# A change to a kernel

A Trainium2 kernel in Tile for eight cores. Each change is traced through the code before it is run; then its result is given, and at the end why.

## The inputs

From the reference program:

~~~python
D_MODEL = 2048
BATCH = 1
SEQ = 512
DEPTH = 1
HEAD_DIM = 128
D_MIX = D_MODEL
D_CONV = D_MIX // 4
D_FOX = (3 * D_MIX) // 8
D_NSA = D_MIX - D_CONV - D_FOX
H_FOX = D_FOX // HEAD_DIM
H_NSA = D_NSA // HEAD_DIM
NSA_KV_HEADS = 2
NSA_GROUP = H_NSA // NSA_KV_HEADS
NSA_KV_DIM = NSA_KV_HEADS * HEAD_DIM
CONV_WIDTH = 3
Q_BLOCK = 128
CMP_LEN = 32
CMP_STRIDE = 16
CMP_HIDDEN = 256
SEL_LEN = 64
SEL_TOPK = 16
WINDOW = 512
REL_BUCKETS = 32
REL_MAX_DIST = 128
NORM_EPS = 1e-6
NEG_BIG = -1e30
FORCED_SCORE = 1e4
N_IN = 4 * D_CONV + 4 * D_FOX + H_FOX + 2 * D_NSA + 6 * NSA_KV_DIM + 3 * H_NSA
kernel_name = "hybrid_conv_fox_nsa_trunk"
_drawn_inputs = setup_float32
def setup_float32(seed: int = 0) -> dict:
    key = jax.random.key(0)
    ks = jax.random.split(key, 18)
    f32 = jnp.float32
    def nrm(k, shape, sc):
        return jax.random.normal(k, shape, f32) * sc
    flat_cmp = CMP_LEN * HEAD_DIM
    return {
        'x': nrm(ks[0], (BATCH, SEQ, D_MODEL), 1.0),
        'c': nrm(ks[1], (BATCH, D_MODEL), 1.0),
        'w_ada': nrm(ks[2], (DEPTH, D_MODEL, 3 * D_MODEL), 0.5 * D_MODEL ** -0.5),
        'b_ada': nrm(ks[3], (DEPTH, 3 * D_MODEL), 0.02),
        'pre_norm': 1.0 + nrm(ks[4], (DEPTH, D_MODEL), 0.05),
        'post_norm': 1.0 + nrm(ks[5], (DEPTH, D_MODEL), 0.05),
        'w_in': nrm(ks[6], (DEPTH, D_MODEL, N_IN), D_MODEL ** -0.5),
        'b_forget': jax.random.uniform(ks[7], (DEPTH, H_FOX), f32, 1.0, 4.0),
        'conv_w': nrm(ks[8], (DEPTH, CONV_WIDTH, D_CONV), CONV_WIDTH ** -0.5),
        'cmp_pe_k': nrm(ks[9], (DEPTH, CMP_LEN, HEAD_DIM), 0.5),
        'cmp_w1_k': nrm(ks[10], (DEPTH, flat_cmp, CMP_HIDDEN), flat_cmp ** -0.5),
        'cmp_w2_k': nrm(ks[11], (DEPTH, CMP_HIDDEN, HEAD_DIM), 2.0 * CMP_HIDDEN ** -0.5),
        'cmp_pe_v': nrm(ks[12], (DEPTH, CMP_LEN, HEAD_DIM), 0.5),
        'cmp_w1_v': nrm(ks[13], (DEPTH, flat_cmp, CMP_HIDDEN), flat_cmp ** -0.5),
        'cmp_w2_v': nrm(ks[14], (DEPTH, CMP_HIDDEN, HEAD_DIM), 2.0 * CMP_HIDDEN ** -0.5),
        'w_out': nrm(ks[15], (DEPTH, D_MIX, D_MODEL), D_MIX ** -0.5),
        'rel_bias': nrm(ks[16], (REL_BUCKETS, H_NSA), 0.5),
    }
def setup_float32(seed=0):
    import zlib
    import numpy as np
    out = dict(_drawn_inputs(seed))
    spreads = {}
    factors = {'post_norm': 3.658, 'cmp_pe_k': 3.112}
    for name, (base, spread) in spreads.items():
        noise = np.random.default_rng([zlib.crc32(name.encode()), seed]).standard_normal(out[name].shape)
        drawn = base * np.exp(spread * noise) if base else spread * noise
        out[name] = __import__('jax').numpy.asarray(drawn.astype(out[name].dtype))
    for name, factor in factors.items():
        out[name] = (out[name] * factor).astype(out[name].dtype)
    return out
def setup_inputs():
    return {k: jnp.asarray(v).astype(jnp.bfloat16) for k, v in setup_float32(0).items()}
~~~

## The kernel

This version passes the check below.

~~~python
import math
import numpy as np
import concourse.bass as bass
from concourse import mybir
F32 = mybir.dt.float32
BF = mybir.dt.bfloat16
AF = mybir.ActivationFunctionType
OP = mybir.AluOpType
AX = mybir.AxisListType
GROUP = [list(range(8))]
NEG = -1.0e30
SCALE = 128 ** -0.5
def input_shard_spec():
    c8 = ("core_a", "core_b", "hbm")
    return {
        "w_out": (None, None, c8),
        "cmp_w1_k": (None, None, ("core_b", "hbm")),
        "cmp_w1_v": (None, None, ("core_b", "hbm")),
    }
def _bucket(n):
    n = np.maximum(n, 0)
    nf = np.maximum(n, 16).astype(np.float32)
    large = 16 + (np.log(nf / np.float32(16)).astype(np.float32) / np.float32(math.log(8.0))
                  * np.float32(16)).astype(np.int32)
    return np.where(n < 16, n, np.minimum(large, 31))
def _tables():
    import ml_dtypes
    bf = ml_dtypes.bfloat16
    m = np.arange(1024)
    dist = 511 - m
    onehot = np.zeros((33, 1024), np.float32)
    b = np.where(dist >= 0, _bucket(dist), 32)
    onehot[b, m] = 1.0
    rev = np.eye(32)[::-1]
    def put(blocks):
        t = np.zeros((128, 128))
        for src, dst in blocks:
            t[32 * src:32 * src + 32, 32 * dst:32 * dst + 32] = rev
        return t
    t0 = put([(3, j) for j in range(4)])
    t1 = put([(3, 0), (3, 1)])
    for j in range(4):
        for base in (0, 32, 64):
            t0[base + j, 32 * j:32 * j + 32] = 1.0
            if j < 2:
                t1[base + 4 + j, 32 * j:32 * j + 32] = 1.0
    t2 = put([(0, 0), (0, 1), (1, 2), (1, 3)])
    t3 = put([(2, 0), (2, 1), (3, 2), (3, 3)])
    ty0 = put([(0, 2), (0, 3)])
    ty5 = put([(1, 0), (1, 1)])
    cx = put([(j, j) for j in range(4)])
    cy = put([(0, 0), (1, 1)])
    tabs = np.concatenate([t0, t1, t2, t3, ty0, ty5, cx, cy], axis=1)
    isv = np.array([[0, 0, 0], [0, 0, 0], [1, 1, 1], [1, 1, 1],
                    [0, 0, 0], [0, 0, 0], [1, 1, 0], [0, 1, 1]], np.float32)
    rows = np.arange(64)
    percore = np.zeros((8, 128, 7), np.float32)
    for r in range(8):
        q = np.where(rows < 32, 32 * r + rows, 256 + 32 * r + rows - 32)
        percore[r, 0:64, 3] = q >= 31
    percore[:, :, 0:3] = isv[:, None, :]
    percore[:, :, 4:7] = 1.0 - isv[:, None, :]
    return onehot.astype(bf), np.eye(128).astype(bf), tabs.astype(bf), percore
def kernel(tc, ins, outs):
    nc = tc.nc
    out = outs[0]
    x = ins["x"][0]
    w_in = ins["w_in"][0]
    w_ada = ins["w_ada"][0]
    onehot_d, ident_d, tabs_d, percore_d = [nc.inline_tensor(t, name=f"tab{i}") for i, t in enumerate(_tables())]
    def after(inst, other):
        tc.add_manual_dep(inst.ins, other.ins.name,
                          mybir.DependencyInfo(mybir.DependencyClass.Sync, mybir.DependencyReason.DATA),
                          reason="dma order")
        return inst
    with (
        tc.sbuf_pool(name="const", bufs=1) as cp,
        tc.psum_pool(name="psum", bufs=1) as pp,
        tc.sbuf_pool(name="work", bufs=2) as wp,
        tc.manual_schedule(),
    ):
        def ct(shape, dt, name, tag=None):
            return cp.tile(shape, dt, name=name, tag=tag or name)
        def mm(shape, dt, name):
            return pp.tile(shape, dt, name=name, tag="mm", bufs=3)
        def ps(shape, dt, name):
            return pp.tile(shape, dt, name=name, tag="s", bufs=3)
        def pt(shape, dt, name):
            return pp.tile(shape, dt, name=name, tag="pt", bufs=2)
        modall = ct([128, 8, 4], F32, "modall")
        xnT = ct([128, 16, 8, 64], BF, "xnT")
        wfg = ct([128, 8, 48], BF, "wfg")
        kvall = ct([128, 8, 3, 512], BF, "kvall")
        fall = ct([6, 2, 8, 32], F32, "fall")
        hidall = ct([64, 8, 62], BF, "hidall")
        qz = ct([128, 8, 192], BF, "qz")
        cv = ct([128, 8, 136], BF, "cv")
        yall = [ct([128, 16, 8, 32], BF, f"yall{i}") for i in range(2)]
        ssall = [ct([128, 9, 2], F32, f"ssall{i}") for i in range(2)]
        fin = [ct([128, 2, 8, 256], BF, f"fin{i}") for i in range(2)]
        dests = [modall, xnT, wfg, kvall, fall, hidall, qz, cv, *yall, *ssall, *fin]
        w_v = w_in.rearrange("(k p) c -> p k c", p=128)
        wada_v = w_ada.rearrange("(k p) (s c) -> p k s c", p=128, s=3)
        with tc.collective(replica_groups=GROUP, shared_outs=[d[:] for d in dests], sems=28) as cc:
            sems = iter(cc.sems)
            def send(dst, src, pat, rearr=False):
                s = next(sems)
                kw = {"rearrange": pat} if rearr else {"repeat": pat}
                inc = cc.remote_dma_broadcast_einops(dst, src, remote_sem=s, **kw)
                cc.wait_inc(s, inc, acquire=[dst])
            ident = ct([128, 128], BF, "ident")
            nc.scalar.dma_start(out=ident[:], in_=ident_d[:, :])
            c16 = ct([16, 128], BF, "c16")
            nc.scalar.dma_start(out=c16[:], in_=ins["c"][0].rearrange("(k p) -> k p", p=128))
            rel = ct([33, 7], BF, "rel")
            nc.vector.memset(rel[:], 0.0)
            nc.vector.memset(rel[32:33, :], NEG)
            nc.scalar.dma_start(out=rel[0:32, 0:6], in_=ins["rel_bias"][:, :])
            pid = nc.partition_id()
            xo = ct([64, 2048], BF, "xo", "t3")
            nc.sync.dma_start(out=xo[:], in_=x[bass.ds(pid * 64, 64), :])
            wada = ct([128, 16, 2, 256], BF, "wada", "big")
            wkv = ct([128, 16, 384], BF, "wkv", "t5")
            off_kv = pid * 384 + 2816 + (pid // 4) * 1542
            cuts = [0, 2, 6, 11, 16]
            def load_ada(q, s):
                nc.sync.dma_start(out=wada[:, 8 * q:8 * q + 8, s, :],
                                  in_=wada_v[:, 8 * q:8 * q + 8, s, bass.ds(pid * 256, 256)])
            def load_kv(q):
                k0, k1 = cuts[q], cuts[q + 1]
                return nc.sync.dma_start(out=wkv[:, k0:k1, :], in_=w_v[:, k0:k1, bass.ds(off_kv, 384)])
            small = ct([18, 128], BF, "small")
            load_ada(0, 0)
            for s in range(2):
                nc.sync.dma_start(out=small[2 * s:2 * s + 2, :],
                                  in_=ins["b_ada"][0, 2048 * s:2048 * s + 2048].rearrange("(r p) -> r p", p=128)[bass.ds(pid * 2, 2), :])
            load_ada(0, 1)
            nc.sync.dma_start(out=small[4:6, :], in_=ins["pre_norm"][0].rearrange("(r p) -> r p", p=128)[bass.ds(pid * 2, 2), :])
            nc.sync.dma_start(out=small[6:18, :], in_=ins["conv_w"][0].rearrange("j (k p) -> (j k) p", p=128))
            load_ada(1, 0)
            onehot = ct([33, 800], BF, "onehot")
            nc.sync.dma_start(out=onehot[:], in_=onehot_d[:, bass.ds(224 - pid * 32, 800)])
            load_ada(1, 1)
            load_kv(0)
            load_kv(1)
            warm = ct([1, 8], F32, "warm")
            nc.vector.memset(warm[:], 0.0)
            nc.scalar.activation(warm[:], warm[:], AF.Tanh)
            th = ct([16, 128], F32, "th")
            nc.scalar.activation(th[:], c16[:], AF.Tanh, scale=0.5)
            cs = ct([16, 128], BF, "cs")
            nc.vector.scalar_tensor_tensor(cs[:], th[:], 1.0, c16[:], OP.add, OP.mult)
            neghalf = ct([128, 4], F32, "neghalf")
            nc.gpsimd.memset(neghalf[:], -0.5)
            sq = ct([64, 2048], BF, "sq", "t2")
            ss = ct([64, 2], F32, "ss")
            nc.scalar.activation(sq[:, 0:1024], xo[:, 0:1024], AF.Square, accum_out=ss[:, 0:1])
            nc.vector.scalar_tensor_tensor(sq[:, 1024:2048], xo[:, 1024:2048], 1.0, xo[:, 1024:2048], OP.mult, OP.mult, accum_out=ss[:, 1:2])
            ms = ct([64, 1], F32, "ms")
            nc.vector.tensor_tensor(ms[:], ss[:, 0:1], ss[:, 1:2], OP.add)
            nc.vector.tensor_scalar(ms[:], ms[:], 1.0 / 2048, 1e-6, OP.mult, OP.add)
            rs = ct([64, 1], F32, "rs")
            nc.gpsimd.tensor_tensor(rs[:], ms[:], neghalf[0:64, 0:1], OP.pow)
            pct = pt([128, 16], BF, "pct")
            nc.tensor.transpose(pct[:], cs[:], ident[0:16, 0:16])
            cT = ct([128, 16], BF, "cT")
            nc.vector.tensor_scalar(cT[:], pct[:], 0.5, None, OP.mult)
            xn = ct([64, 2048], BF, "xn", "t4")
            xoT = ct([128, 16, 64], BF, "xoT")
            pxt = ps([128, 16, 64], BF, "pxt")
            for q in range(2):
                nc.vector.tensor_scalar(xn[:, 1024 * q:1024 * q + 1024], xo[:, 1024 * q:1024 * q + 1024], rs[:], None, OP.mult)
                for k in range(8 * q, 8 * q + 8):
                    nc.tensor.transpose(pxt[:, k, :], xn[:, k * 128:(k + 1) * 128], ident[0:64, 0:64])
            nc.scalar.copy(xoT[:, 0:8], pxt[:, 0:8])
            nc.scalar.copy(xoT[:, 8:16], pxt[:, 8:16])
            def send_x(q):
                k0, k1 = cuts[q], cuts[q + 1]
                send(xnT[:, k0:k1], xoT[:, k0:k1], "R p t f -> S p t R f")
            send_x(0)
            psm = pt([128, 18], BF, "psm")
            nc.tensor.transpose(psm[:], small[:], ident[0:18, 0:18])
            sc = ct([128, 18], F32, "sc")
            nc.vector.tensor_copy(sc[:], psm[:])
            cw = sc[:, 6:18].rearrange("p (j k) -> p j k", j=3)
            pmod = pt([128, 4], F32, "pmod")
            for q in range(2):
                for s in range(2):
                    for k in range(8 * q, 8 * q + 8):
                        for hf in range(2):
                            nc.tensor.matmul(pmod[:, 2 * s + hf:2 * s + hf + 1], wada[:, k, s, hf * 128:hf * 128 + 128], cT[:, k:k + 1],
                                             start=k == 0 and s == 0 and hf == 0, stop=k == 15, skip_group_check=True)
            mod = ct([128, 4], F32, "mod")
            nc.vector.tensor_tensor(mod[:], pmod[:], sc[:, 0:4], OP.add)
            mod_i = nc.vector.scalar_tensor_tensor(mod[:, 2:4], mod[:, 2:4], 1.0, sc[:, 4:6], OP.add, OP.mult)
            send(modall[:], mod[:], "R p f -> S p R f")
            send_x(1)
            send_x(2)
            vb = ct([7, 800], BF, "vb")
            for hf in range(2):
                pv = ps([7, 400], F32, "pv")
                nc.tensor.matmul(pv[:], rel[:], onehot[:, hf * 400:(hf + 1) * 400], start=True, stop=True)
                nc.scalar.copy(vb[:, hf * 400:(hf + 1) * 400], pv[:])
            vd = nc.dram_tensor("vd", [7, 800], BF)
            after(load_kv(2), mod_i)
            load_kv(3)
            wfgo = ct([128, 2, 24], BF, "wfgo")
            wr = w_in.rearrange("(r j p) c -> r p j c", r=8, p=128)
            nc.sync.dma_start(out=wfgo[:, :, 0:6], in_=wr[bass.ds(pid, 1), :, :, 4352:4358].rearrange("o p j c -> (o p) j c"))
            nc.sync.dma_start(out=wfgo[:, :, 6:24], in_=wr[bass.ds(pid, 1), :, :, 7430:7448].rearrange("o p j c -> (o p) j c"))
            nc.sync.dma_start(out=vd[:, :], in_=vb[:])
            percore = ct([128, 7], F32, "percore")
            nc.sync.dma_start(out=percore[:], in_=percore_d[bass.ds(pid, 1), :, :].rearrange("o p c -> (o p) c"))
            wqz = ct([128, 16, 384], BF, "wqz")
            off_qz = pid * 384 + 2048 + ((pid + 2) // 4) * 1542 + ((pid + 2) // 8) * 12
            for q in range(2):
                nc.sync.dma_start(out=wqz[:, 8 * q:8 * q + 8, :], in_=w_v[:, 8 * q:8 * q + 8, bass.ds(off_qz, 384)])
            FX = ct([128, 768], BF, "FX")
            bx = ct([128, 2, 512], BF, "bx")
            by = ct([64, 2, 512], BF, "by")
            for a in range(2):
                o = 256 * (1 - a)
                nc.sync.dma_start(out=bx[:, a], in_=bass.AP(vd, 800 + o, [[800, 4], [1, 32], [1, 512]]))
                nc.sync.dma_start(out=by[:, a], in_=bass.AP(vd, o, [[4000, 2], [1, 32], [1, 512]]))
            nc.sync.dma_start(out=FX[96:128, 0:512], in_=bass.AP(vd, 800 * 6, [[1, 32], [1, 512]]))
            nc.sync.dma_start(out=FX[96:128, 512:768], in_=bass.AP(vd, 800 * 6 + 256, [[1, 32], [1, 256]]))
            bf6 = ct([6, 1], BF, "bf6")
            nc.sync.dma_start(out=bf6[:], in_=ins["b_forget"].rearrange("o h -> h o"))
            tabs = ct([128, 8, 128], BF, "tabs")
            nc.sync.dma_start(out=tabs[:].rearrange("p a f -> p (a f)"), in_=tabs_d[:, :])
            wco = ct([128, 2, 16, 256], BF, "wco", "big")
            wcv = wco[:, 0]
            wo = wco[:, 1]
            nc.sync.dma_start(out=wcv, in_=w_v[:, :, bass.ds(pid * 256, 256)])
            pe = ct([64, 128], BF, "pe")
            nc.sync.dma_start(out=pe[0:32, :], in_=ins["cmp_pe_k"][0])
            nc.sync.dma_start(out=pe[32:64, :], in_=ins["cmp_pe_v"][0])
            w1 = ct([128, 32, 64], BF, "w1", "t1")
            w2 = ct([64, 2, 4, 128], BF, "w2")
            nc.sync.dma_start(out=w2[:, 0], in_=ins["cmp_w2_k"][0].rearrange("(r h) d -> h r d", h=64))
            nc.sync.dma_start(out=w2[:, 1], in_=ins["cmp_w2_v"][0].rearrange("(r h) d -> h r d", h=64))
            cvs = ct([128, 8, 2, 2, 34], BF, "cvs")
            nc.gpsimd.memset(cvs[:, 0, :, 0, 0:2], 0.0)
            ones = ct([1, 128], BF, "ones")
            nc.gpsimd.memset(ones[:], 1.0)
            nc.gpsimd.memset(FX[0:96, :], 0.0)
            zero6 = ct([6, 512], F32, "zero6")
            nc.gpsimd.memset(zero6[:], 0.0)
            G = ct([128, 2, 5], F32, "G")
            nc.gpsimd.memset(G[:], 1.0)
            for i in range(2):
                nc.gpsimd.memset(ssall[i][:, 8], 1e-6)
            Gc = ct([128, 2, 2], F32, "Gc")
            nc.gpsimd.memset(Gc[:], 0.0)
            kcv = ct([128, 3, 512], BF, "kcv")
            nc.gpsimd.memset(kcv[:, 2, 32:512], 0.0)
            o32 = ct([128, 128], F32, "o32")
            nc.gpsimd.memset(o32[:], 1.0 / 32)
            hT = xnT[:].rearrange("p k r f -> p k (r f)")
            kvs = ct([128, 3, 512], BF, "kvs", "t4")
            pk = [mm([128, 512], F32, f"pk{t}") for t in range(3)]
            def kv_mm(k, t):
                nc.tensor.matmul(pk[t][:], wkv[:, k, t * 128:(t + 1) * 128], hT[:, k], start=k == 0, stop=k == 15)
            for k in range(16):
                r, hf = divmod(k, 2)
                shift, scale = modall[:, r, hf:hf + 1], modall[:, r, 2 + hf:3 + hf]
                if k % 4 == 3:
                    nc.scalar.activation(hT[:, k], hT[:, k], AF.Identity, bias=shift, scale=scale)
                else:
                    nc.vector.tensor_scalar(hT[:, k], hT[:, k], scale, shift, OP.mult, OP.add)
                if k == 2:
                    pace = ct([128, 1], BF, "pace")
                    nc.gpsimd.tensor_copy(pace[:], hT[:, 2, 0:1])
                    send_x(3)
                    send(wfg[:], wfgo[:].rearrange("p j c -> p (j c)"), "R p f -> S p R f")
                if k < 12:
                    for t in range(3):
                        kv_mm(k, t)
            for t in range(3):
                for k in range(12, 16):
                    kv_mm(k, t)
            how = ct([128, 16, 2, 32], BF, "how", "t2")
            for a in range(2):
                nc.gpsimd.tensor_copy(how[:, :, a], hT[:, :, bass.ds(256 * a + pid * 32, 32)])
            kts = [wp.tile([128, 512], BF, name="kt", tag="kt", bufs=3) for _ in range(3)]
            nc.scalar.copy(kts[0][:], pk[0][:])
            nc.vector.tensor_copy(kts[1][:], pk[1][:])
            nc.scalar.copy(kts[2][:], pk[2][:])
            wfgk = wfg[:].rearrange("p r (j c) -> p (r j) c", j=2)
            pf = pt([6, 64], F32, "pf")
            for k in range(16):
                nc.tensor.matmul(pf[:], wfgk[:, k, 0:6], how[:, k].rearrange("p a f -> p (a f)"), start=k == 0, stop=k == 15)
            fz = ct([6, 64], F32, "fz")
            nc.vector.tensor_scalar(fz[:], pf[:], bf6[:], None, OP.add)
            fa = ct([6, 64], F32, "fa")
            nc.scalar.activation(fa[:], fz[:], AF.Abs)
            fe = ct([6, 64], F32, "fe")
            nc.scalar.activation(fe[:], fa[:], AF.Exp, scale=-1.0)
            pg = pt([64, 18], F32, "pg")
            for k in range(16):
                nc.tensor.matmul(pg[:], how[:, k].rearrange("p a f -> p (a f)"), wfgk[:, k, 6:24], start=k == 0, stop=k == 15)
            gt = ct([64, 18], F32, "gt")
            nc.scalar.activation(gt[:], pg[:], AF.Tanh, scale=0.5)
            fl = ct([6, 64], F32, "fl")
            nc.scalar.activation(fl[:], fe[:], AF.Ln, bias=1.0)
            nc.scalar.activation(warm[:], warm[:], AF.Tanh)
            qzs = ct([128, 8, 3, 2, 32], BF, "qzs", "t3")
            def kv_form(t):
                pn_ = pt([128, 512], BF, "pnat")
                for b in range(4):
                    nc.tensor.transpose(pn_[:, b * 128:(b + 1) * 128], kts[t][:, b * 128:(b + 1) * 128], ident[:])
                nc.vector.tensor_scalar(kts[t][:], kts[t][:], percore[:, 4 + t:5 + t], None, OP.mult)
                return nc.vector.scalar_tensor_tensor(kvs[:, t], pn_[:], percore[:, t:t + 1], kts[t][:], OP.mult, OP.add)
            def kv_send(t):
                send(kvall[:, :, t], kvs[:, t], "R p f -> S p R f")
            def qz_mm(pq, t, ks):
                for k in ks:
                    nc.tensor.matmul(pq[:], wqz[:, k, t * 128:(t + 1) * 128], hT[:, k], start=k == 0, stop=k == 15)
            def qz_evac(pq, t):
                v = pq[:].rearrange("p (a s f) -> p s a f", a=2, s=8)
                nc.scalar.copy(qzs[:, 0:4, t], v[:, 0:4])
                return nc.vector.tensor_copy(qzs[:, 4:8, t], v[:, 4:8])
            xc = ct([128, 4, 256], BF, "xc")
            pn = ct([128, 256], BF, "pn")
            bgr = ct([1, 256], BF, "bgr")
            wadag = ct([128, 16, 256], BF, "wadag", "t5")
            pq = ps([128, 512], F32, "pq")
            qz_mm(pq, 0, range(0, 2))
            kv_form(0)
            kv_send(0)
            gs = ct([64, 18], F32, "gs")
            nc.vector.tensor_scalar(gs[:], gt[:], 0.5, 0.5, OP.mult, OP.add)
            gso = ct([64, 18], F32, "gso")
            nc.vector.tensor_scalar(gso[:], gs[:], percore[0:64, 3:4], None, OP.mult)
            fm = ct([6, 64], F32, "fm")
            nc.vector.tensor_scalar(fm[:], fz[:], 0.0, None, OP.min)
            fs = ct([6, 2, 32], F32, "fs")
            nc.vector.tensor_tensor(fs[:].rearrange("p a f -> p (a f)"), fl[:], fm[:], OP.subtract)
            send(fall[:], fs[:], "R p t f -> S p t R f")
            qz_mm(pq, 0, range(2, 8))
            kv_form(1)
            kv_send(1)
            qz_mm(pq, 0, range(8, 12))
            ppe = pt([128, 64], BF, "ppe")
            nc.tensor.transpose(ppe[:], pe[:], ident[0:64, 0:64])
            kv_form(2)
            kv_send(2)
            qz_mm(pq, 0, range(12, 16))
            qz_evac(pq, 0)
            nc.vector.tensor_copy(kcv[:, 2, 0:32], ppe[:, bass.ds((pid // 4) * 32, 32)])
            kv = kvall[:].rearrange("p r t f -> p (r t) f")
            for a in range(2):
                rows = slice(32 * a, 32 * a + 32)
                for j, (m0, c0) in enumerate([(2, 4), (2, 5), (1, 1), (1, 2)]):
                    nc.gpsimd.tensor_copy(G[32 * j:32 * j + 32, a, m0:m0 + 3], gs[rows, c0:c0 + 13:6])
                    nc.gpsimd.tensor_copy(Gc[32 * j:32 * j + 32, a, 0:1], gso[rows, 3 + 3 * j:4 + 3 * j])
                for j in range(2):
                    nc.gpsimd.tensor_copy(Gc[32 * j:32 * j + 32, a, 1:2], gso[rows, 15 * j:15 * j + 1])
            pq = ps([128, 512], F32, "pq")
            qz_mm(pq, 1, range(16))
            cum = ct([6, 512], F32, "cum")
            nc.vector.tensor_tensor_scan(cum[:], fall[:].rearrange("p a r f -> p (a r f)"), zero6[:], 0.0, OP.add, OP.add)
            r1 = ct([6, 512], F32, "r1")
            nc.vector.tensor_copy(FX[0:6, 0:512], cum[:])
            nc.vector.tensor_tensor(r1[:], cum[:], FX[0:6, 0:512], OP.subtract)
            nc.vector.tensor_copy(FX[32:38, 0:512], r1[:])
            nc.vector.tensor_tensor(r1[:], r1[:], FX[32:38, 0:512], OP.subtract)
            nc.vector.tensor_copy(FX[64:70, 0:512], r1[:])
            nc.vector.tensor_copy(FX[0:96, 512:768], FX[0:96, 0:256])
            qz_evac(pq, 1)
            pq = ps([128, 512], F32, "pq")
            qz_mm(pq, 2, range(16))
            nc.vector.tensor_copy(kcv[:, 0:2], kv[:, bass.ds(12 + (pid // 4) * 2, 2), :])
            qz_i = qz_evac(pq, 2)
            send(qz[:], qzs[:].rearrange("p s t a f -> p s (t a f)"), "R p S f -> S p R f", rearr=True)
            qzv = qz[:].rearrange("p r (t f) -> p (r t) f", t=3)
            after(nc.sync.dma_start(out=w1[:], in_=ins["cmp_w1_k"][0].rearrange("(l d) h -> d l h", d=128), cond=pid < 4), qz_i)
            nc.sync.dma_start(out=w1[:], in_=ins["cmp_w1_v"][0].rearrange("(l d) h -> d l h", d=128), cond=pid >= 4)
            nc.sync.dma_start(out=wadag[:], in_=wada_v[:, :, 2, bass.ds(pid * 256, 256)])
            nc.sync.dma_start(out=bgr[:], in_=ins["b_ada"][:, bass.ds(pid * 256 + 4096, 256)])
            nc.sync.dma_start(out=pn[:], in_=ins["post_norm"][:, bass.ds(pid * 256, 256)].to_broadcast([128, 256]))
            def conv_steps():
                for t in range(2):
                    pc = mm([128, 512], F32, "pc")
                    for k in range(16):
                        nc.tensor.matmul(pc[:], wcv[:, k, t * 128:(t + 1) * 128], hT[:, k], start=k == 0, stop=k == 15)
                        if k < 15:
                            yield
                    pcv = pc[:].rearrange("p (a s f) -> p a s f", a=2, s=8)
                    pcs = pc[:].rearrange("p (a s f) -> p s a f", a=2, s=8)
                    nc.scalar.copy(cvs[:, 0:4, t, :, 2:34], pcs[:, 0:4])
                    nc.vector.tensor_copy(cvs[:, 4:8, t, :, 2:34], pcs[:, 4:8])
                    nc.vector.tensor_copy(cvs[:, 1:8, t, 0, 0:2], pcv[:, 0, 0:7, 30:32])
                    nc.vector.tensor_copy(cvs[:, 1:8, t, 1, 0:2], pcv[:, 1, 0:7, 30:32])
                    nc.vector.tensor_copy(cvs[:, 0, t, 1, 0:2], pcv[:, 0, 7, 30:32])
                    yield
                send(cv[:], cvs[:].rearrange("p s t a f -> p s (t a f)"), "R p S f -> S p R f", rearr=True)
            conv_gen = conv_steps()
            def fill(gen, n):
                for _ in range(n):
                    next(gen, None)
            cvv = cv[:].rearrange("p r (t a f) -> p (r t) a f", t=2, a=2)
            qs = ct([128, 12, 64], BF, "qs")
            nc.vector.tensor_scalar(qs[:, 0:6], qzv[:, 0:6], SCALE, None, OP.mult)
            nc.vector.tensor_scalar(qs[:, 6:12], qzv[:, 12:18], SCALE, None, OP.mult)
            zt = ct([128, 12, 64], BF, "zt")
            sz = ct([128, 12, 64], BF, "sz")
            def z_silu(i):
                zin = qzv[:, 6 + 12 * i:12 + 12 * i]
                nc.scalar.activation(zt[:, 6 * i:6 * i + 6], zin, AF.Tanh, scale=0.5)
                nc.gpsimd.tensor_scalar(zt[:, 6 * i:6 * i + 6], zt[:, 6 * i:6 * i + 6], 0.5, 0.5, OP.mult, OP.add)
                nc.gpsimd.tensor_tensor(sz[:, 6 * i:6 * i + 6], zt[:, 6 * i:6 * i + 6], zin, OP.mult)
            yT = ct([128, 2, 16, 32], BF, "yT")
            units = [("f", h, 0) for h in range(6)] + [("n", h, br) for h in range(6) for br in range(2)]
            seq = [(a, i) for a in range(2) for i in range(5)]
            st = [dict() for _ in seq]
            po = [None, None]
            po_open = [False, False]
            def fx(a, w):
                return FX[:, 512:512 + w] if a == 0 else FX[:, 0:w]
            def stage_scores(n):
                a, i = seq[n]
                w = 256 if a == 0 else 512
                us = units[4 * i:4 * i + 4]
                R = 32 * len(us)
                S = st[n]["S"] = ps([128, w], F32, "S")
                first = [[(0, fx(a, w))], [(1, fx(a, w)), (4, by[:, a, 0:w])], [(2, bx[:, a, 0:w])], [(3, bx[:, a, 0:w])], [(5, by[:, a, 0:w])]][i]
                for m, (tb, mv) in enumerate(first):
                    kk = 64 if tb >= 4 else 128
                    nc.tensor.matmul(S[0:R], tabs[0:kk, tb, 0:R], mv, start=m == 0, stop=False, skip_group_check=True)
                for j, (kind, h, br) in enumerate(us):
                    q, k = (qs[:, h], kv[:, h]) if kind == "f" else (qs[:, 6 + h], kv[:, 16 + 4 * br + h // 3])
                    nc.tensor.matmul(S[32 * j:32 * j + 32, :], q[:, 32 * a:32 * a + 32], k[:, 0:w], start=False, stop=True,
                                     tile_position=(0, 32 * j), skip_group_check=True)
            def rows_of(n):
                return 64 if seq[n][1] == 4 else 128
            def stage_max(n):
                R = rows_of(n)
                nm = st[n]["nm"] = wp.tile([128, 1], F32, name="nm", tag="nm", bufs=4)
                nc.vector.tensor_reduce(nm[0:R], st[n]["S"][0:R], AX.X, OP.max, negate=True)
            def stage_exp(n):
                a, i = seq[n]
                R = rows_of(n)
                w = 256 if a == 0 else 512
                P = st[n]["P"] = wp.tile([128, 512], BF, name="P", tag="P", bufs=3)
                sm = st[n]["sm"] = wp.tile([128, 1], F32, name="sm", tag="sm", bufs=4)
                nc.scalar.activation(P[0:R, 0:w], st[n]["S"][0:R], AF.Exp, bias=st[n]["nm"][0:R], accum_out=sm[0:R])
            def stage_norm(n):
                a, i = seq[n]
                R = rows_of(n)
                w = 256 if a == 0 else 512
                rc = wp.tile([128, 1], F32, name="rc", tag="rc", bufs=4)
                nc.vector.reciprocal(rc[0:R], st[n]["sm"][0:R])
                P = st[n]["P"]
                nc.vector.tensor_scalar(P[0:R, 0:w], P[0:R, 0:w], rc[0:R], G[0:R, a, i:i + 1], OP.mult, OP.mult)
            def stage_flip(n):
                a, i = seq[n]
                R = rows_of(n)
                nb = 2 if a == 0 else 4
                pT = pt([128, 4, 128], BF, "pT")
                P = st[n]["P"]
                for b in range(nb):
                    nc.tensor.transpose(pT[:, b, 0:R], P[0:R, b * 128:(b + 1) * 128], ident[0:R, 0:R])
                PT = st[n]["PT"] = wp.tile([128, 4, 128], BF, name="PT", tag="PT", bufs=3)
                if n % 3 == 2:
                    nc.vector.tensor_copy(PT[:, 0:nb, 0:R], pT[:, 0:nb, 0:R])
                else:
                    nc.scalar.copy(PT[:, 0:nb, 0:R], pT[:, 0:nb, 0:R])
            def pv_mm(a, dst, lhsT, rhs):
                nc.tensor.matmul(dst, lhsT, rhs, start=not po_open[a], stop=True, skip_group_check=True)
                po_open[a] = True
            def stage_pv(n):
                a, i = seq[n]
                nb = 2 if a == 0 else 4
                PT = st[n]["PT"]
                if po[a] is None:
                    po[a] = mm([128, 12, 32], F32, f"po{a}")
                us = units[4 * i:4 * i + 4]
                for b in range(nb):
                    if i in (2, 3):
                        h = us[0][1]
                        for br in range(2):
                            pv_mm(a, po[a][:, 6 + h:8 + h], kv[:, 18 + 4 * br + h // 3, b * 128:(b + 1) * 128],
                                  PT[:, b].rearrange("p (x y f) -> p y x f", x=2, y=2)[:, br])
                    else:
                        for j, (kind, h, br) in enumerate(us):
                            vt = 6 + h if kind == "f" else 18 + 4 * br + h // 3
                            pv_mm(a, po[a][:, h if kind == "f" else 6 + h], kv[:, vt, b * 128:(b + 1) * 128], PT[:, b, 32 * j:32 * j + 32])
            def pv_cmp(a):
                for (xx, j0, h, nh) in [(0, 0, 1, 2), (0, 2, 3, 2), (1, 0, 0, 1), (1, 1, 5, 1)]:
                    pv_mm(a, po[a][:, 6 + h:6 + h + nh], vc[:, h // 3], PTc[:, a, xx, 32 * j0:32 * j0 + 32 * nh])
            def y_mul(a, h0, h1):
                nc.vector.tensor_tensor(yT[:, a, 4 + h0:4 + h1], po[a][:, h0:h1], sz[:, h0:h1, 32 * a:32 * a + 32], OP.mult)
            def y_send(a, t0, t1):
                send(yall[a][:, t0:t1], yT[:, a, t0:t1], "R p t f -> S p t R f")
            py = [None, None]
            def out_steps(a, order):
                py[a] = mm([128, 2, 256], F32, f"py{a}")
                for i, t in enumerate(order):
                    for b in range(2):
                        nc.tensor.matmul(py[a][:, b], yall[a][:, t, 4 * b:4 * b + 4].rearrange("p r f -> p (r f)"), wo[:, t],
                                         start=i == 0 and b == 0, stop=i == 15, skip_group_check=True)
                    yield
            rst = [None, None]
            def post_a(a):
                ssl = ct([128, 2], F32, f"ssl{a}")
                for b in range(2):
                    jk = wp.tile([128, 256], BF, name="jk", tag="jk", bufs=1)
                    nc.scalar.activation(jk[:], py[a][:, b], AF.Square, scale=2048 ** -0.5, accum_out=ssl[:, b:b + 1])
                send(ssall[a][:, 0:8], ssl[:], "R p f -> S p R f")
                yg = ct([128, 2, 256], F32, f"yg{a}")
                for b in range(2):
                    nc.vector.tensor_tensor(yg[:, b], py[a][:, b], gg[:], OP.mult)
                return yg
            def post_b(a, yg):
                sst = ct([128, 2], F32, f"sst{a}")
                nc.vector.tensor_reduce(sst[:], ssall[a][:].rearrange("p r b -> p b r"), AX.X, OP.add)
                r = ct([128, 2], F32, f"rst{a}")
                nc.gpsimd.tensor_tensor(r[:], sst[:], neghalf[:, 0:2], OP.pow)
                fo = ct([128, 2, 256], BF, f"fo{a}")
                for b in range(2):
                    nc.vector.scalar_tensor_tensor(fo[:, b], yg[:, b], r[:, b:b + 1], xc[:, 2 * a + b], OP.mult, OP.add)
                send(fin[a][:], fo[:], "R p b f -> S p b R f")
                ov = out[0].rearrange("(b p) (r f) -> p b r f", p=128, r=8)
                for b in range(2):
                    (nc.sync if b % 2 == 0 else nc.scalar).dma_start(out=ov[:, 2 * a + b], in_=fin[a][:, b])
            def mlp():
                ph = pt([64, 3, 31], F32, "ph")
                for l in range(32):
                    nc.tensor.matmul(ph[:], w1[:, l], kcv[:, :, l:l + 481:16], start=l == 0, stop=l == 31)
                pb = ct([64, 2], F32, "pb")
                nc.vector.tensor_copy(pb[:, 0:1], ph[:, 2, 0:1])
                nc.vector.tensor_scalar(pb[:, 1:2], pb[:, 0:1], 0.5, None, OP.mult)
                hth = ct([64, 2, 31], F32, "hth")
                nc.scalar.activation(hth[:], ph[:, 0:2], AF.Tanh, bias=pb[:, 1:2], scale=0.5)
                hb = ct([64, 2, 31], F32, "hb")
                nc.vector.tensor_scalar(hb[:], ph[:, 0:2], pb[:, 0:1], None, OP.add)
                hid = ct([64, 62], BF, "hid")
                hid_i = nc.vector.scalar_tensor_tensor(hid[:].rearrange("p (g n) -> p g n", g=2), hth[:], 1.0, hb[:], OP.add, OP.mult)
                send(hidall[:], hid[:], "R p f -> S p R f")
                after(nc.sync.dma_start(out=wo, in_=ins["w_out"][0].rearrange("(k p) c -> p k c", p=128)), hid_i)
                nc.sync.dma_start(out=xc[:], in_=x.rearrange("(b p) c -> p b c", p=128)[:, :, bass.ds(pid * 256, 256)])
            kc = ct([128, 62], BF, "kc")
            vc = ct([31, 2, 128], BF, "vc")
            PTc = ct([31, 2, 2, 128], BF, "PTc")
            def cmp_kv():
                pkc = pt([128, 62], F32, "pkc")
                for r in range(4):
                    nc.tensor.matmul(pkc[:], w2[:, 0, r], hidall[:, r], start=r == 0, stop=r == 3)
                nc.vector.tensor_scalar(kc[:], pkc[:], 0.5, None, OP.mult)
                pvc = pt([31, 2, 128], F32, "pvc")
                for g in range(2):
                    for r in range(4):
                        nc.tensor.matmul(pvc[:, g], hidall[:, 4 + r, g * 31:g * 31 + 31], w2[:, 1, r], start=r == 0, stop=r == 3)
                nc.vector.tensor_scalar(vc[:], pvc[:], 0.5, None, OP.mult)
            def cmp_scores():
                Sc = pt([128, 2, 2, 31], F32, "Sc")
                for a in range(2):
                    nc.tensor.matmul(Sc[:, a, 0], tabs[:, 6], bx[:, a, 31:512:16], start=a == 0, stop=False, skip_group_check=True)
                    nc.tensor.matmul(Sc[:, a, 1], tabs[0:64, 7], by[:, a, 31:512:16], start=False, stop=False, skip_group_check=True)
                    for xx, j, h in [(0, 0, 1), (0, 1, 2), (0, 2, 3), (0, 3, 4), (1, 0, 0), (1, 1, 5)]:
                        nc.tensor.matmul(Sc[32 * j:32 * j + 32, a, xx], qs[:, 6 + h, 32 * a:32 * a + 32], kc[:, (h // 3) * 31:(h // 3) * 31 + 31],
                                         start=False, stop=True, tile_position=(0, 32 * j), skip_group_check=True)
                s4 = Sc[:].rearrange("p a x n -> p (a x) n")
                nmc = ct([128, 4], F32, "nmc")
                nc.vector.tensor_reduce(nmc[:], s4, AX.X, OP.max)
                Pd = ct([128, 4, 31], F32, "Pd")
                nc.vector.tensor_tensor(Pd[:], s4, nmc[:].unsqueeze(2).to_broadcast([128, 4, 31]), OP.subtract)
                nc.scalar.activation(Pd[:], Pd[:], AF.Exp)
                return Pd
            def cmp_norm(Pd):
                smc = ct([128, 4], F32, "smc")
                nc.vector.tensor_reduce(smc[:], Pd[:], AX.X, OP.add)
                nc.vector.reciprocal(smc[:], smc[:])
                nc.vector.tensor_tensor(smc[:], smc[:], Gc[:].rearrange("p a x -> p (a x)"), OP.mult)
                Pc = ct([128, 4, 31], BF, "Pc")
                nc.vector.tensor_tensor(Pc[:], Pd[:], smc[:].unsqueeze(2).to_broadcast([128, 4, 31]), OP.mult)
                return Pc
            def cmp_flip(Pc):
                pTc = pt([31, 4, 128], BF, "pTc")
                for t in range(4):
                    nc.tensor.transpose(pTc[:, t], Pc[:, t], ident[:])
                nc.scalar.copy(PTc[:].rearrange("p a x f -> p (a x) f"), pTc[:])
            cy = ct([128, 4, 2, 34], F32, "cy")
            cz = ct([128, 4, 2, 32], F32, "cz")
            cz2 = ct([128, 4, 2, 32], F32, "cz2")
            czt = ct([128, 4, 2, 32], F32, "czt")
            def conv_gate_a():
                nc.scalar.activation(czt[:], cvv[:, 12:16, :, 2:34], AF.Tanh, scale=0.5)
                nc.gpsimd.tensor_tensor(cy[:], cvv[:, 8:12], cvv[:, 0:4], OP.mult)
                for j in range(3):
                    wj = cw[:, j, :].unsqueeze(2).unsqueeze(3).to_broadcast([128, 4, 2, 32])
                    dst = cz if j == 0 else cz2
                    nc.gpsimd.tensor_tensor(dst[:], cy[:, :, :, j:j + 32], wj, OP.mult)
                    if j:
                        nc.gpsimd.tensor_tensor(cz[:], cz[:], cz2[:], OP.add)
            def conv_gate_b():
                nc.gpsimd.tensor_tensor(cz[:], cz[:], cvv[:, 4:8, :, 2:34], OP.mult)
                nc.gpsimd.tensor_scalar(czt[:], czt[:], 0.5, 0.5, OP.mult, OP.add)
                nc.gpsimd.tensor_tensor(czt[:], czt[:], cvv[:, 12:16, :, 2:34], OP.mult)
                nc.gpsimd.tensor_tensor(yT[:].rearrange("p a t f -> p t a f")[:, 0:4], czt[:], cz[:], OP.mult)
            gg = ct([128, 256], F32, "gg")
            def gate_row():
                pgr = pt([128, 256], F32, "pgr")
                nc.tensor.matmul(pgr[0:32], ones[:, 0:32], bgr[:], start=True, stop=False, tile_position=(0, 0), skip_group_check=True)
                for k in range(16):
                    j = k % 4
                    nc.tensor.matmul(pgr[32 * j:32 * j + 32], cT[:, k:k + 1].to_broadcast([128, 32]), wadag[:, k],
                                     start=1 <= k < 4, stop=k >= 12, tile_position=(0, 32 * j), skip_group_check=True)
                grow = ct([128, 256], F32, "grow")
                nc.vector.tensor_copy(grow[:], pgr[:])
                return grow
            def gate_fold(grow):
                pgb = pt([128, 256], F32, "pgb")
                nc.tensor.matmul(pgb[:], o32[:], grow[:], start=True, stop=True)
                nc.vector.tensor_tensor(gg[:], pgb[:], pn[:], OP.mult)
            def step(n, f1=0, f2=0, gen=None):
                if n < 10:
                    stage_scores(n)
                    stage_max(n)
                if 0 <= n - 2 < 10:
                    stage_flip(n - 2)
                if gen:
                    fill(gen, f1)
                if n < 10:
                    stage_exp(n)
                if 0 <= n - 1 < 10:
                    stage_norm(n - 1)
                if 0 <= n - 3 < 10:
                    stage_pv(n - 3)
                if gen:
                    fill(gen, f2)
            fill(conv_gen, 11)
            step(0, 2, 2, conv_gen)
            step(1, 2, 2, conv_gen)
            z_silu(0)
            step(2, 2, 2, conv_gen)
            mlp()
            step(3, 2, 2, conv_gen)
            z_silu(1)
            step(4, 4, 4, conv_gen)
            y_mul(0, 0, 4)
            cmp_kv()
            conv_gate_a()
            step(5)
            y_mul(0, 4, 6)
            y_send(0, 4, 10)
            Pd = cmp_scores()
            step(6)
            Pc = cmp_norm(Pd)
            grow = gate_row()
            cmp_flip(Pc)
            step(7)
            gate_fold(grow)
            pv_cmp(0)
            y_mul(0, 6, 12)
            y_send(0, 10, 16)
            conv_gate_b()
            y_send(0, 0, 4)
            y_send(1, 0, 4)
            out_a = out_steps(0, list(range(4, 16)) + list(range(4)))
            step(8, 2, 2, out_a)
            y_mul(1, 0, 4)
            step(9, 3, 2, out_a)
            y_mul(1, 4, 6)
            pv_cmp(1)
            y_mul(1, 6, 7)
            y_send(1, 4, 11)
            step(10, 2, 3, out_a)
            y_mul(1, 7, 9)
            fill(out_a, 16)
            ygA = post_a(0)
            out_b = out_steps(1, range(16))
            step(11, 4, 4, out_b)
            y_mul(1, 9, 11)
            y_send(1, 11, 15)
            step(12, 0, 0)
            y_mul(1, 11, 12)
            y_send(1, 15, 16)
            post_b(0, ygA)
            fill(out_b, 16)
            ygB = post_a(1)
            post_b(1, ygB)
~~~

## The check

Each version is built for the chip and then run in the instruction-level simulator with its race detector on. The run must end, and the outputs must be finite and agree with the reference within bounds. A version can fail by a data race, a semaphore race, a deadlock, NaN or inf, wrong values, a read of memory that it has not written, or a refusal by the build. The simulator fills memory that was never written with NaN and refuses most reads of bytes that still belong to an earlier tile. Tile gives a tile its slot at its first write; tiles of one tag take their slots in the order in which the code first writes them, while other ready work may be reordered; a deadlock over slots is found when the kernel is built.

## Change 1, to the kernel above

~~~diff
--- before.py
+++ after.py
@@ -2,6 +2,8 @@
 import numpy as np
 import concourse.bass as bass
 from concourse import mybir
+from concourse.kernels.custom_comms.operand import DstId, remote_transfer
+from concourse.libnrt import PhysicalAddress, get_dma_mask_from_physical, logical_to_physical_core_id
 F32 = mybir.dt.float32
 BF = mybir.dt.bfloat16
 AF = mybir.ActivationFunctionType
@@ -97,7 +99,7 @@
         cv = ct([128, 8, 136], BF, "cv")
         yall = [ct([128, 16, 8, 32], BF, f"yall{i}") for i in range(2)]
         ssall = [ct([128, 9, 2], F32, f"ssall{i}") for i in range(2)]
-        fin = [ct([128, 2, 8, 256], BF, f"fin{i}") for i in range(2)]
+        fin = [ct([128, 8, 2, 256], BF, f"fin{i}") for i in range(2)]
         dests = [modall, xnT, wfg, kvall, fall, hidall, qz, cv, *yall, *ssall, *fin]
         w_v = w_in.rearrange("(k p) c -> p k c", p=128)
         wada_v = w_ada.rearrange("(k p) (s c) -> p k s c", p=128, s=3)
@@ -520,10 +522,21 @@
                 fo = ct([128, 2, 256], BF, f"fo{a}")
                 for b in range(2):
                     nc.vector.scalar_tensor_tensor(fo[:, b], yg[:, b], r[:, b:b + 1], xc[:, 2 * a + b], OP.mult, OP.add)
-                send(fin[a][:], fo[:], "R p b f -> S p b R f")
+                send_first(fin[a][:], fo[:])
                 ov = out[0].rearrange("(b p) (r f) -> p b r f", p=128, r=8)
                 for b in range(2):
-                    (nc.sync if b % 2 == 0 else nc.scalar).dma_start(out=ov[:, 2 * a + b], in_=fin[a][:, b])
+                    nc.sync.dma_start(out=ov[:, 2 * a + b], in_=fin[a][:, :, b])
+            def send_first(dst, src):
+                s = next(sems)
+                for arm in tc.SwitchCoreId([mybir.EngineType.Pool]):
+                    rank = arm.logical % 8
+                    chip = [logical_to_physical_core_id(arm.logical - rank + r, arm.node_id_4, trn_type="TRN2") for r in range(8)]
+                    pa = PhysicalAddress.from_phys(chip[0])
+                    cc.remote_dma_fused([remote_transfer(
+                        dst_ids=[DstId(rid=pa.rid, pnc=pa.pnc)], remote_sem=s.sem, src=src.rearrange("p b f -> p (b f)"), dst=dst[:, rank].rearrange("p b f -> p (b f)"),
+                        dma_engine_mask=get_dma_mask_from_physical(chip[rank], chip[0]))])
+                    if rank == 0:
+                        cc.wait_inc(s, sum(get_dma_mask_from_physical(c, chip[0]).bit_count() for c in chip), acquire=[dst])
             def mlp():
                 ph = pt([64, 3, 31], F32, "ph")
                 for l in range(32):
~~~

### Trace

1. The diff, hunk by hunk.
 - Imports: `DstId`, `remote_transfer`, `PhysicalAddress`, `get_dma_mask_from_physical`, `logical_to_physical_core_id`.
 - `fin[i]`: shape `[128, 2, 8, 256]` becomes `[128, 8, 2, 256]`, BF16, still in pool `const` under its own tag, still in `dests`.
 - `post_b`: the broadcast `send(fin[a]...)` becomes `send_first(fin[a][:], fo[:])`; both stores go through `nc.sync` and read `fin[a][:, :, b]`.
 - New `send_first`: takes one semaphore from `sems`, opens a Pool switch over core ids, sends to `chip[0]`, and waits only where `rank == 0`.

2. Size and layout of `fin`. Old bytes per partition: 2·8·256·2 = 8192. New: 8·2·256·2 = 8192. No growth, so no space question arises. The destination slice for rank r is `dst[:, rank].rearrange("p b f -> p (b f)")`, which is 512 contiguous elements, 1024 bytes, at byte offset 1024·r. The source `fo` is `[128, 2, 256]`, flattened to 512. Rank 0 writes bytes 0 to 1023, rank 3 writes 3072 to 4095, rank 7 writes 7168 to 8191. The eight slices are disjoint and cover the tile.

3. Does the store pick the matching elements? `ov` is `"(b p) (r f) -> p b r f"`, so `ov[:, 2 * a + b]` is `[128, 8, 256]`. `fin[a][:, :, b]` is `[128, 8, 256]` with a row step of 512 elements. Element (p, r, f) is core r's `fo[p, b, f]`, and core r owns columns 256r to 256r+255, as `xc` takes them from `pid * 256`. For a=0, b=0 rows 0 to 127; for a=1, b=1 rows 384 to 511. The index mapping is right. The partition stays in dim 0, as the Trainium skill's DMA page demands of an SBUF-side DMA operand.

4. Semaphore supply. Sends by the program: one `modall`, four `xnT`, one `wfg`, three `kvall`, one `fall`, one `qz`, one `cv`, one `hidall`, seven `yall`, two `ssall`, two `fin`: 24 in all against `sems=28`. `send_first` draws one per call, so two calls keep the total at 24. Each semaphore serves one transfer set, so a=0 and a=1 cannot satisfy each other's wait.

5. Can rank 0's wait be met early or never? The sender on rank r uses `dma_engine_mask=get_dma_mask_from_physical(chip[rank], chip[0])`, and the waiter sums `get_dma_mask_from_physical(c, chip[0]).bit_count() for c in chip`. The same function and the same pairs appear on both sides, eight terms each, one increment per engine in the mask. Rank 0 sends to itself before its wait, so its own term arrives. All eight cores execute the send arm before anything can block on it. The sum is the full count, and the Trainium skill's DMA page says that only the full count proves that all data landed. Within the printed lines the count balances.

6. Order on rank 0. `cc.wait_inc(s, ..., acquire=[dst])` declares `fin[a]` as acquired, and the two `nc.sync` stores follow in program order and read `fin[a]`. The acquisition is what carries the order from the wait to the stores on SP. `fin[0]` and `fin[1]` have separate tiles, so the second transfer does not overwrite bytes which the first store reads. Putting both stores on one queue changes only issue time, since they read disjoint columns and write disjoint rows of `out`.

7. Sources. `fo{a}` is written by two `scalar_tensor_tensor` operations on VectorE before the call and has its own tag per a. No later write targets it, so a late read by the remote transfer finds unchanged bytes. `yg`, `r` and `xc` are as before. `send_first` is defined in the kernel body ahead of the first `post_b` call, so the name resolves.

8. Who writes `fin[a]` on cores 1 to 7? The former line was `"R p b f -> S p b R f"`, a broadcast in which every destination S received all eight contributions, followed by a wait on each core. Now `pa = PhysicalAddress.from_phys(chip[0])` is the only destination. For rank 1 the arm emits one transfer into `fin[a][:, 1]` of core 0 and nothing locally. For rank 4 and rank 7 the same holds with slices 4 and 7. No other line in the kernel writes `fin`: it appears in its allocation, in `dests`, in `send_first`'s argument and in the stores. There is no memset of it.

9. Do cores 1 to 7 read it? The stores `nc.sync.dma_start(out=ov[:, 2 * a + b], in_=fin[a][:, :, b])` stand after the switch, at the level of `post_b`, with no `cond=` and outside any arm. They therefore run on all eight cores. On core 1 with a=0, b=0 the store reads 8·256 elements in 128 partitions, none of which any core wrote there. The tile has its own tag in `const` and no predecessor, so the bytes are never-written memory, filled with NaN. The same goes for all four stores on each of seven cores.

10. Could that be harmless? The store writes `out` on each core. If `out` were examined only on core 0, the NaN copies elsewhere would not meet the comparison, and core 0's own values would be right by steps 3 to 6. No printed line says that one core's output is taken, and the check requires the outputs to be finite. Whether an unwritten source is refused at the DMA or passes through as NaN is also not printed; the fill described for unwritten memory implies that the value is carried into the output.

11. Weighing. Layout, semaphore counts, the wait on core 0 and the lifetime of `fo` all close. The remaining fault is that seven cores store a tile nobody filled, which holds on every schedule because neither a wait nor a condition separates them from the stores. The forecast is NaN in the outputs of cores 1 to 7, reached through a read of never-written bytes, with the main doubt being whether only core 0's output counts.

Verdict before the run: it produces NaN or inf (chance of passing: 36 in 100).

### Result

The version read memory that it had not written, or went out of bounds.

~~~text
concourse.bass_interp.WorkerFailure: Worker process crashed during simulation: 2 (exit code 1), 3 (exit code 1), 4 (exit code 1), 5 (exit code 1), 6 (exit code 1), 7 (exit code 1), 8 (exit code 1)
Worker 2 raised RuntimeError: Attempt to read data for sbuf tensor fin0_117 (id: 18) accessed memory that's uninitialized
(The other workers' errors are in this exception's `raised`, and on stderr.)
~~~

## Trying a fix

Steps 8 and 9 found it: workers 2 to 8 are the seven cores with rank 1 to 7, and `fin0` is `fin[0]`, which only `chip[0]` receives. Worker 1, rank 0, is absent from the list. The two stores in `post_b` need a condition that lets only core 0 read `fin[a]`; the switch covers Pool alone, so `cond=` on SP fits.

~~~diff
--- before.py
+++ after.py
@@ -526,5 +526,5 @@
                 ov = out[0].rearrange("(b p) (r f) -> p b r f", p=128, r=8)
                 for b in range(2):
-                    nc.sync.dma_start(out=ov[:, 2 * a + b], in_=fin[a][:, :, b])
+                    nc.sync.dma_start(out=ov[:, 2 * a + b], in_=fin[a][:, :, b], cond=pid < 1)
             def send_first(dst, src):
                 s = next(sems)
~~~

The condition covers all four stores, so no core other than 0 reads `fin`. On core 0 each store still waits for the eight counted terms; on the others the join pads the count. The form `cond=pid < ...` already works on SP for `w1`. Semaphores and space stay the same. The main risk is that `out` on cores 1 to 7 is now unwritten and might be examined; a hidden fault in core 0's count is a smaller one. Chance of passing: 80 in 100.

The patched version passed the check.

The run confirms that the check passes with `fin` read on core 0 alone, and that it accepts `out` left unwritten by these stores on the other seven cores; the patched version was not run on a chip. The patch cures the fault: the unwritten tiles are no longer read. It keeps the gather to one core and adds no order. Change 1 had already given up the full `out` that cores 1 to 7 stored; with the patch they store nothing to it. Both calls of `post_b` share the one line, so no other place needs mending.

## Why change 1 failed

Rule, from the check: a store may not read SBUF bytes that its core has neither written nor received. Before change 1 the pattern `"R p b f -> S p b R f"` protected the same stores, since it pushed all eight contributions to every core.

On a chip the stores on the seven other cores would move stale SBUF bytes into `out`; no printed line says whether `out` is common to the cores.

The trace in hindsight. Steps 8 and 9 decided the case and hold, but the form of the failure was forecast wrongly. Step 10, "implies that the value is carried into the output", and step 11, "NaN in the outputs of cores 1 to 7", are false: the simulator refuses the read, so no NaN reaches an output. Step 10's claim that such a refusal "is also not printed" is false too: the check lists "a read of memory that it has not written" as a failure of its own.

Step 5, "before anything can block on it", rests on a wrong picture of the wait: `cc.wait_inc` by default executes nothing and holds no engine; accesses to the acquired buffer wait. Step 11's "neither a wait nor a condition" is false in its first half: after the join the stores wait on every core, for a count which the join pads on ranks 1 to 7. Such a wait brings no data there.

The recounts hold: 24 sends against 28 semaphores, 8192 bytes, four stores per core. The balance of increments is supported by the patched version, which keeps those lines and ends. Its pass also answers step 10's doubt in part: the check does not need these stores on cores 1 to 7.

To carry over. When a broadcast to all cores becomes a transfer to one core, check every later read of the destination on the other cores: each must be conditional on the receiving core or have another writer.
